# A change to a kernel

A Trainium2 kernel in raw Bass. Each change is traced through the code before it is run; then its result is given, and at the end why.

## The inputs

From the reference program:

~~~python
D_MODEL = 1024
BATCH = 1
SEQ = 256
DEPTH = 4
N_MIXERS = 3
N_LAYERS_A = (DEPTH + 2) // 3
N_LAYERS_B = (DEPTH + 1) // 3
N_LAYERS_C = DEPTH // 3
HEAD_DIM = 64
ROT_DIM = HEAD_DIM // 4
ROPE_THETA = 500000.0
NORM_EPS = 1e-6
NEG_INF = -1e30
Q_BLOCK = 128
DIFF_HEADS = D_MODEL // (2 * HEAD_DIM)
DIFF_QK_WIDTH = DIFF_HEADS * 2 * HEAD_DIM
DIFF_V_DIM = 2 * HEAD_DIM
DIFF_SUBLN_EPS = 1e-5
MOBA_HEADS = D_MODEL // HEAD_DIM
MOBA_BLOCK = 256
MOBA_TOPK = 3
NSA_HEADS = D_MODEL // HEAD_DIM
NSA_GROUPS = NSA_HEADS // 4
NSA_REP = NSA_HEADS // NSA_GROUPS
NSA_Q_BLOCK = 64
CMP_LEN = 32
CMP_STRIDE = 16
CMP_HIDDEN = 4 * HEAD_DIM
SLC_BLOCK = 64
SLC_TOPK = 16
WINDOW = 512
FORCED_SCORE = 1e9
NSA_KV_WIDTH = NSA_GROUPS * HEAD_DIM
NSA_IN_WIDTH = NSA_HEADS * HEAD_DIM + 6 * NSA_KV_WIDTH + 3 * NSA_HEADS
D_FF = 2816
DEPTH_2 = 2
RET_HEADS = D_MODEL // 128
RET_QK_DIM = 64
RET_V_DIM = 128
RET_QK = RET_HEADS * RET_QK_DIM
RET_V = RET_HEADS * RET_V_DIM
CHUNK = 128
N_MOD = 6
def setup_inputs(seed=0):
    out = dict(first_inputs(seed))
    for name, value in second_inputs(seed + 1).items():
        if name != "x":
            out[name + "_2"] = value
    return out
def setup_inputs(seed=0):
    import zlib
    import numpy as np
    out = dict(_drawn_inputs(seed))
    spreads = {}
    factors = {'b_ada_2': 8.0, 'norm1_2': 8.0, 'pool_scale_2': 8.0, 'norm2_2': 8.0, 'final_norm_2': 2.869}
    for name, (base, spread) in spreads.items():
        noise = np.random.default_rng([zlib.crc32(name.encode()), seed]).standard_normal(out[name].shape)
        drawn = base * np.exp(spread * noise) if base else spread * noise
        out[name] = jnp.asarray(drawn.astype(out[name].dtype))
    for name, factor in factors.items():
        out[name] = (out[name] * factor).astype(out[name].dtype)
    return out
~~~

## The kernel

This version passes the check below. Parts that the changes do not touch are left out, as marked.

~~~python
import math
from contextlib import ExitStack
import numpy as np
import concourse.bass as bass
from concourse import mybir
F32 = mybir.dt.float32
F32R = mybir.dt.float32r
BF16 = mybir.dt.bfloat16
ALU = mybir.AluOpType
ACT = mybir.ActivationFunctionType
AX = mybir.AxisListType
P = 128
D = 1024
S = 256
KC = D // P
FF = 2816
FC = FF // P
JP = FC // 2
TW = 2048
NRAW = 4
# ... lines 21 to 24 left out
def shape_constants():
    q, k = np.arange(P)[:, None], np.arange(P)[None, :]
    causal = np.where(k <= q, 0.0, NEG).astype(np.float32)
    mask = np.concatenate([causal, np.zeros((P, P), np.float32), causal], 1)
    pos = np.arange(S)
    cend = np.arange(15) * 16 + 31
    cmask = np.where(cend[None, :] <= pos[:, None], 0.0, NEG).astype(np.float32)
    cmask = cmask.reshape(2, P, 15).transpose(1, 0, 2).reshape(P, 30)
    rowv = (pos >= 31).astype(np.float32).reshape(2, P).T
    bm = np.zeros((P, 4), np.float32)
    for h in range(4):
        bm[32 * h:32 * h + 15, h] = 1.0
    def rope(theta, half):
        f = (np.float32(theta) ** (-np.arange(half, dtype=np.float32) / np.float32(half))).astype(np.float32)
        a = pos.astype(np.float32)[:, None] * f[None, :]
        return [np.asarray(g(a), np.float32).reshape(2, P, half).transpose(1, 0, 2).reshape(P, 2 * half)
                for g in (np.cos, np.sin)]
    c8, s8 = rope(500000.0, 8)
    c32, s32 = rope(10000.0, 32)
    small = np.concatenate([np.eye(P, dtype=np.float32), mask, cmask, rowv, bm, c8, s8, c32, s32], 1)
    decay = np.zeros((P, 8, 384), np.float64)
    for h in range(8):
        g = 1.0 - 2.0 ** (-5.0 - h)
        m = np.arange(P)[:, None]
        n = np.arange(S)[None, :]
        decay[:, h, 0:256] = np.where(n >= m, g ** np.maximum(n - m, 0), 0.0)
        decay[:, h, 256:384] = decay[:, h, 0:128]
    decay = (decay * SCALE).astype(np.float32).reshape(P, 3072)
    pool = np.zeros((4, S, S), np.float64)
    for g, w in enumerate((2, 4, 8, 16)):
# ... lines 55 to 58 left out
    pool = pool.astype(np.float32).reshape(4, 2, P, S).transpose(2, 0, 1, 3).reshape(P, 2048)
    return np.ascontiguousarray(small), decay, np.ascontiguousarray(pool)
# ... lines 61 to 73 left out
BLOCKS = {"ffn": JP, "ffn2": JP, "diff": 6, "moba": 6, "nsa": 6, "mix2": 11}
MIX = ("diff", "moba", "nsa", "mix2")
FFN = ("ffn", "ffn2")
class Step:
    def __init__(self, k, kind, i, j=0, ada=()):
        self.k, self.kind, self.i, self.j, self.ada = k, kind, i, j, list(ada)
        self.t = {}
class Tile:
    def __init__(self, kind, loads, width=None, what=None, step=None):
        self.kind, self.loads, self.width, self.what, self.step = kind, loads, width, what, step
class Gain:
    def __init__(self, i, src, rows, free, after):
        self.buf, self.turn, self.src, self.rows, self.free, self.after = i % 4, i // 4 + 1, src, rows, free, after
def build(nc, a, out, mods):
    ctx = ExitStack()
    with ctx:
        def sb(name, shape, dt=F32, where=ctx):
            return where.enter_context(nc.sbuf_tensor(name, shape, dt))
        def sem(name):
            return ctx.enter_context(nc.semaphore(name))
        RAW = [sb(f"RAW{i}", [P, TW]) for i in range(NRAW)]
        HI = [sb(f"HI{i}", [P, HW], F32R) for i in range(NSPLIT)]
        LO = [sb(f"LO{i}", [P, HW], F32R) for i in range(NSPLIT)]
        XH = sb("XH", [P, KC, S], F32R)
        XL = sb("XL", [P, KC, S], F32R)
        H = sb("H", [P, 2, D])
# ... lines 100 to 107 left out
        GC = sb("GC", [P, 2, KC])
# ... lines 109 to 114 left out
        ident = cst("ident")
        blocks = [(l, b) for l in range(2) for b in range(12)]
        mixers = [("diff", 0), ("moba", 0), ("nsa", 0), ("diff", 1)]
        steps = []
        for i in range(4):
            steps.append(Step(len(steps), "ffn", i, 0, blocks[6 * i:6 * i + 3]))
            steps.append(Step(len(steps), mixers[i][0], i, mixers[i][1]))
            steps.append(Step(len(steps), "ffn", i, 1, blocks[6 * i + 3:6 * i + 6]))
        for l in range(2):
            steps.append(Step(len(steps), "mix2", l, l))
            steps.append(Step(len(steps), "ffn2", l, l))
        NK = len(steps)
        for st in steps:
            st.fold = st.kind not in ("mix2", "ffn2")
        def before(k, per):
            return sum(per.get(st.kind, 0) for st in steps[:k])
        plan = []
# ... lines 132 to 142 stand in the diff
                plan.append(Tile("w", [(lambda r: r[:, :].rearrange("p (c n) -> p c n", c=2),
                                        w[r0:r0 + 256, :].rearrange("(c p) n -> p c n", p=P))], HW, None, st))
        def tile_cols(w, c0, nw, half, st, kind="w", what=None):
            plan.append(Tile(kind, [(lambda r: r[:, 0:4 * nw].rearrange("p (c n) -> p c n", c=4),
                                     w[half * 512:(half + 1) * 512, c0:c0 + nw].rearrange("(c p) n -> p c n", p=P))],
                             2 * nw, what, st))
        def tiles_proj(w, st):
            for c0, nw in blocks_of(WIDTH[st.kind]):
                tile_cols(w, c0, nw, 0, st)
                tile_cols(w, c0, nw, 1, st)
        def tiles_ffn(w_in, w_out, st):
            for jp in range(JP):
                tile_ffn_in(w_in, jp, 0, st)
                tile_ffn_in(w_in, jp, 1, st)
                if 1 <= jp <= 6 and (jp - 1) // 2 < len(st.ada):
                    q, half = (jp - 1) // 2, (jp - 1) % 2
                    l, blk = st.ada[q]
                    tile_cols(a["w_ada_2"][l], blk * 512, 512, half, st, "ada", (q, half))
            tile_rows(w_out, st)
        for st in steps:
            if st.kind == "ffn":
                tiles_ffn(a["ffn_w_in"][st.i, st.j], a["ffn_w_out"][st.i, st.j], st)
            elif st.kind == "ffn2":
                tiles_ffn(a["w_ffn_in_2"][st.i], a["w_ffn_out_2"][st.i], st)
            elif st.kind == "mix2":
                tiles_proj(a["w_in_2"][st.i], st)
                for name in ("w_pool_o_2", "w_ret_o_2", "w_out_2"):
                    tile_rows(a[name][st.i], st)
            else:
                tiles_proj(a[f"{st.kind}_w_in"][st.j], st)
                if st.kind == "nsa":
                    for kv in range(2):
                        for h in range(2):
                            plan.append(Tile("raw", [(lambda r: r[:, :].rearrange("p (c n) -> p c n", c=8),
                                                      a["nsa_cmp_w1"][st.j, kv, h * 1024:(h + 1) * 1024, :]
                                                      .rearrange("(c p) n -> p c n", p=P))], None, None, st))
                tile_rows(a[f"{st.kind}_w_out"][st.j], st)
        split_of, landings, ada_n, raw_n = [], [0] * NRAW, 0, 0
        raws = []
        for i, t in enumerate(plan):
            t.i, t.buf = i, i % NRAW
            landings[t.buf] += 16 * len(t.loads)
            t.landed = landings[t.buf]
            if t.kind == "w":
                t.n0 = len(split_of)
                split_of += [(t, 0), (t, 1)]
            elif t.kind == "ada":
                t.n0, ada_n = ada_n, ada_n + 1
            else:
                t.n0, raw_n = raw_n, raw_n + 1
                raws.append(t)
        NS = len(split_of)
        def gains_at(n):
            st = split_of[n][0].step
            if not st.fold or n >= st.w0 + 4 * BLOCKS[st.kind]:
                return None
            k2 = (n - st.w0) % 4
            return [GC[:, st.k % 2, 2 * k2 + c:2 * k2 + c + 1] for c in range(2)]
        for st in steps:
            mine = [t.n0 for t in plan if t.step is st and t.kind == "w"]
            st.w0, st.w1 = mine[0], mine[-1] + 2
# ... lines 204 to 210 stand in the diff
        s_cs = sem("s_cs")
        s_nw = sem("s_nw")
        s_mixw = sem("s_mixw")
        s_b = [sem(f"s_b{i}") for i in range(2)]
        s_mods = sem("s_mods")
        s_out = sem("s_out")
        s_hi = sem("s_hi")
        s_lo = sem("s_lo")
        s_used = sem("s_used")
        s_rawu = sem("s_rawu")
        s_ada = sem("s_ada")
        s_adm = sem("s_adm")
        s_row = sem("s_row")
        s_end0 = sem("s_end0")
        s_sq = sem("s_sq")
        s_y = sem("s_y")
# ... lines 227 to 305 left out
        for k in range(NK + 1):
# ... lines 307 to 310 left out
            b.fold = k < NK and steps[k].fold
            b.coef = 0.5 if k > 0 and steps[k - 1].kind == "ffn" else 1.0
            b.at = dict(n)
            b.na = 2 if b.add == "normed" else 0
            if b.na and not b.fold:
# ... lines 316 to 322 left out
            n["v"] += b.na
            n["h"] += 4 if b.add else 0
            n["pw"] += 2 + b.na
            n["pv"] += 2
            n["u"] += 0 if b.fold else 4
            n["m"] += 0 if b.fold else 4
            n["rg"] += 1 if b.mod else 0
            n["fl"] += 4 if k < NK else 0
            b.after = dict(n)
            bounds.append(b)
        ng = a["norm_g"]
        gains, freed = [], [None] * 4
        def gain(src, rows=1, after=None):
            i = len(gains)
            g = Gain(i, src.partition_broadcast(P) if rows == 1 else src, rows, freed[i % 4], after)
            freed[i % 4] = "open"
            gains.append(g)
# ... lines 340 to 346 stand in the diff
            else:
                l = steps[b.k].i
                w, r = (("norm1_2", 0) if steps[b.k].kind == "mix2" else ("norm2_2", 3))
                ready = 16 * sum(len(x.ada) for x in steps[:b.k - 1])
                b.g = gain(a[w][l])
                b.sc = gain(mods[l, (r + 1) * D:(r + 2) * D], after=(s_mods, ready))
                b.sh = gain(mods[l, r * D:(r + 1) * D])
            freed[b.g.buf] = (s_u, b.after["u"])
            if b.mod:
                freed[b.sc.buf] = (s_rg, b.after["rg"])
                freed[b.sh.buf] = (s_m, b.after["m"])
        def gain_of_add(b, st):
            if st.kind == "ffn":
                b.g1 = gain(ng[st.i, 1 if st.j == 0 else 5, :])
            elif st.kind in ("mix2", "ffn2"):
                b.g1 = gain(mods[st.i, (5 if st.kind == "ffn2" else 2) * D:][0:D])
            else:
                b.g1 = gain(ng[st.i, 3, :])
            freed[b.g1.buf] = (s_y, b.after["y"])
        gains_for(bounds[0])
        for st in steps:
            st.bands = []
            if st.kind == "mix2":
                st.bands = [gain(a["band"][:, q * D:(q + 1) * D], rows=P) for q in range(2)]
                for q, g in enumerate(st.bands):
                    freed[g.buf] = (s_pb, before(st.k, {"mix2": 4}) + 2 * q + 2)
            gain_of_add(bounds[st.k + 1], st)
            gains_for(bounds[st.k + 1])
        for st in steps:
# ... lines 376 to 378 left out
            with ph:
# ... lines 380 to 386 left out
                elif st.kind in ("diff", "moba"):
# ... lines 388 to 401 left out
                elif st.kind == "nsa":
# ... lines 403 to 407 left out
                    x["KC"] = sb(f"KC{k}", [P, 4, 2, 16], F32, ph)
# ... lines 409 to 445 left out
        signals = {
            "sg": {"ffn": JP, "ffn2": JP}, "af": {"ffn": JP, "ffn2": JP},
            "ah": {"ffn": JP, "ffn2": JP}, "al": {"ffn": JP, "ffn2": JP}, "tf": {"ffn": JP, "ffn2": JP},
            "ada": {"ffn": 24}, "adm": {"ffn": 3}, "row": {"ffn": 3}, "mods": {"ffn": 48},
            "b0": {"ffn": 32}, "b1": {"ffn": 16},
# ... lines 451 to 461 left out
            "pb": {"mix2": 4}, "pl": {"mix2": 4}, "pg": {"mix2": 4}, "ph": {"mix2": 4}, "pll": {"mix2": 4},
            "pe0": {"mix2": 2}, "pd": {"mix2": 2}, "gt": {"mix2": 4}, "gm": {"mix2": 4},
            "wf": {"mix2": 4}, "wh": {"mix2": 4}, "wl": {"mix2": 4},
        }
        for st in steps:
            st.c = {name: before(st.k, per) for name, per in signals.items()}
        def stats_of(k, t):
            c = (k % 2) * 16 + 8 * t
            return [ST[:, c + j:c + j + 1] for j in range(8)]
        def part(x, h):
            return x[:, h * 512:(h + 1) * 512]
        def root_of(st, t):
            b = bounds[st.k]
            return stats_of(st.k, t)[7], b.at["pw"] + b.na + t + 1
        def end_token(st, t):
            return (s_end0, st.k + 1) if t == 0 else (s_used, st.w1)
# ... lines 478 to 485 stand in the diff
                    if old.kind == "w":
                        e.wait_ge(s_lo, old.n0 + 2)
                    elif old.kind == "ada":
# ... lines 489 to 496 stand in the diff
            e.wait_ge(s_out, 32)
        @block.tensor
        def _(e):
            def taken(n):
                e.wait_ge(s_lo, n + 1)
                return n % NSPLIT
            def turn(dst, srcs):
                for c, v in enumerate(srcs):
                    i = e.transpose(dst[:, c * P:(c + 1) * P], v, ident)
                return i
            def flip(t, h, b, signal, rows=M):
                turn(ps[:, b, :], [rows[:, t, (4 * h + c) * P:(4 * h + c + 1) * P] for c in range(4)]).then_inc(signal, 1)
            def first_rows(k):
# ... lines 510 to 516 stand in the diff
            def last_hook(st, k, t, chunks):
                if (k, t) == (chunks - 2, 1) and bounds[st.k + 1].fold:
                    first_rows(st.k + 1)
            def tokens_by(n, k2, t, b, nw, xh, xl):
                s = n % NSPLIT
                if xh is not None:
                    e.wait_ge(s_xh, xh)
                for c in range(2):
                    k = 2 * k2 + c
                    for q in (HI, LO):
                        e.matmul(ps[:, b + t, 0:nw], XH[:, k, t * P:(t + 1) * P], q[s][:, c * nw:(c + 1) * nw],
                                 start=(k == 0 and q is HI), stop=False)
                if xl is not None:
                    e.wait_ge(s_xl, xl)
                for c in range(2):
                    k = 2 * k2 + c
                    i = e.matmul(ps[:, b + t, 0:nw], XL[:, k, t * P:(t + 1) * P], HI[s][:, c * nw:(c + 1) * nw],
                                 start=False, stop=(k == 7))
                return i
            def first_block(st, nw):
                b = bounds[st.k]
# ... lines 538 to 544 stand in the diff
                        e.wait_ge(s_xl, fl + 1 + h)
                        flip(1, h, h, s_fl, H if st.fold else M)
                for k2 in range(4):
                    if st.fold and k2 == 3:
                        second_rows()
                    taken(st.w0 + k2)
                    tokens_by(st.w0 + k2, k2, 0, 2, nw, fl + 1 + k2 // 2, fl + 1 + k2 // 2)
                if not st.fold:
                    second_rows()
                for k2 in range(4):
                    tokens_by(st.w0 + k2, k2, 1, 2, nw, fl + 3 + k2 // 2, fl + 3 + k2 // 2).then_inc(s_used, 1)
            def later_block(st, n, nw):
                b = 2 * ((n + 1) % 2)
                if n >= 2:
                    e.wait_ge(s_cp, st.c["cp"] + n - 1)
                for k2 in range(4):
                    w = st.w0 + 4 * n + k2
# ... lines 562 to 565 left out
            def rows_by(w, th, tl, chunks, groups, ready, hook, end0):
                k0 = 0
                for size in groups:
                    for t in range(2):
                        for k in range(k0, k0 + size):
# ... lines 571 to 582 left out
                            elif k == chunks - 1:
# ... lines 584 to 588 left out
            def ffn(st):
# ... lines 590 to 610 left out
                def ready(k, t):
                    if (k, t) == (0, 0):
                        e.wait_ge(s_al, c["al"] + JP - 1)
                    elif (k, t) == (FC - 2, 0):
                        e.wait_ge(s_al, c["al"] + JP)
                def hook(k, t):
# ... lines 617 to 619 left out
                    if t == 1 and k in (4, 8, 12) and k // 4 - 1 < len(st.ada):
# ... lines 621 to 624 left out
                        elif q == 2:
# ... lines 626 to 634 left out
            def scores(st, i, q, k, decay=False):
                b = 2 * (i % 2)
                for j in range(2):
                    if decay:
                        ops = ((0, 256, k(j, 0, 128), q(j, 0, 256)), (256, 128, k(j, 128, 128), q(j, 128, 128)))
                    else:
                        ops = ((0, 128, q(j, 0, 128), k(j, 0, 128)), (128, 256, q(j, 128, 128), k(j, 0, 256)))
                    masked = not decay
                    for m, (c0, nw, x, y) in enumerate(ops):
                        o = e.matmul(ps[:, b + j, c0:c0 + nw], x, y, start=not (masked and m), stop=not masked,
                                     skip_group_check=masked)
                if masked:
                    IB, MB = st.t["IB"], st.t["MB"]
                    if i == 0:
                        e.wait_ge(s_mk, st.c["mk"] + 1)
                    for j in range(2):
                        for c0 in (0, 256):
# ... lines 652 to 659 stand in the diff
                if i >= 1:
                    e.wait_ge(s_pt, st.c["pt"] + i)
                for j in range(nj):
                    o = turn(ps[:, 4 + j, :], [SB[:, i % 3, j, c * P:(c + 1) * P] for c in range(3)])
                o.then_inc(s_pf, 1)
            def outputs(st, i, src, u, b, nj, dv, v):
                for j in range(nj):
                    for t in range(2):
                        for kt in range(t + 1):
                            c0 = (0, 128, 256)[t + kt]
                            o = e.matmul(ps[:, b, (t * nj + j) * dv:(t * nj + j + 1) * dv], src[:, u, j, c0:c0 + P],
                                         v(j, kt), start=(kt == 0), stop=(kt == t))
                o.then_inc(s_mix, 1)
            def rows_of_outputs(st, w, hook, end0):
                def ready(k, t):
                    if k % 4 == 0:
                        e.wait_ge(s_ol, st.c["ol"] + 2 * (k // 4) + t + 1)
# ... lines 677 to 684 left out
            def turns_of_qk(st, n):
                TM = st.t["TM"]
                e.wait_ge(s_rt, st.c["rt"] + n + 1)
                turned_block(st, n, [TM[:, t, n * 512 + c * P:n * 512 + (c + 1) * P] for t in range(2) for c in range(4)])
            def softmax_attention(st):
# ... lines 690 to 692 left out
                def row(X, i):
                    return lambda j, c0, n: X[64 * j:64 * j + 64, i, c0:c0 + n]
# ... lines 695 to 702 left out
                clock()
# ... lines 704 to 734 left out
            def nsa(st):
                c, x = st.c, st.t
                TM, QT, KSW, DT, E, HS, HK, HV, KC, VB, PC, PTC = (x[v] for v in (
                    "TM", "QT", "KSW", "DT", "E", "HS", "HK", "HV", "KC", "VB", "PC", "PTC"))
# ... lines 739 to 741 left out
                for n, (_, nw) in enumerate(blocks_of(2608)):
# ... lines 743 to 748 left out
                    elif n == 3:
                        doubled(2, 0)
                        doubled(3, 1)
                    elif n == 4:
                        doubled(4, 0)
                    elif n == 5:
# ... lines 755 to 757 left out
                for kv in range(2):
                    for h in range(2):
                        r = raws[2 * kv + h]
                        e.wait_ge(s_raw[r.buf], r.landed)
                        for q in range(8):
                            cc = 8 * h + q
                            i = e.matmul(ps[0:60, kv, 0:256], E[:, kv, cc].rearrange("p g n -> p (g n)"),
                                         RAW[r.buf][:, q * 256:(q + 1) * 256], start=(cc == 0), stop=(cc == 15))
                        i.then_inc(s_rawu, 1)
                def q_row(i):
                    return lambda j, c0, w: QT[64 * j:64 * j + 64, i % 8, c0:c0 + w]
                def k_row(i):
                    return lambda j, c0, w: KSW[64 * j:64 * j + 64, i // 8, (i % 8) // 2, c0:c0 + w]
                def value(i):
                    c0 = (1792, 2304)[i // 8] + ((i % 8) // 2) * 64
                    return lambda j, kt: TM[:, kt, c0:c0 + 64]
# ... lines 774 to 795 left out
                for t in range(2):
                    for hp in range(8):
                        c0 = (t * 8 + hp) * 32
                        i = e.matmul(ps[:, 5, c0:c0 + 32], QT[:, hp, t * P:(t + 1) * P],
                                     KC[:, hp // 2].rearrange("p u n -> p (u n)"), start=True, stop=True)
                i.then_inc(s_cs2, 1)
                e.wait_ge(s_vb, 4)
                clock()
# ... lines 804 to 849 left out
            def mix2(st):
                c, x = st.c, st.t
                TQ, QT, KT, VV, PI, PL, WG = (x[v] for v in ("TQ", "QT", "KT", "VV", "PI", "PL", "WG"))
# ... lines 853 to 862 left out
                for g in range(4):
                    band = st.bands[g // 2]
                    if g % 2 == 0:
                        e.wait_ge(s_g[band.buf], 16 * band.turn)
                    bd = G[band.buf][:, (g % 2) * 512:(g % 2) * 512 + 512]
# ... lines 868 to 879 left out
                def row(X, i):
                    return lambda j, c0, n: X[64 * j:64 * j + 64, i, c0:c0 + n]
# ... lines 882 to 901 left out
                            e.wait_ge(s_gm, c["gm"] + h + 1)
                            flip(0, h, h, s_wf)
                rows_of_outputs(st, st.w0 + 48, beside, s_pe0)
                def both(k, t):
                    if k == 0 and t == 0:
                        e.wait_ge(s_gt, c["gt"] + 2)
                    if k % 4 == 0:
                        e.wait_ge(s_wl, c["wl"] + 2 * t + k // 4 + 1)
                def second(k, t):
                    if (k, t) == (1, 0):
                        for h in range(2):
                            e.wait_ge(s_gm, c["gm"] + 3 + h)
                            flip(1, h, 2 + h, s_wf)
                rows_by(st.w0 + 56, lambda k, t: XH[:, k, t * P:(t + 1) * P], lambda k, t: XL[:, k, t * P:(t + 1) * P],
                        8, [4, 4], both, second, s_end0)
            for st in steps:
                b = bounds[st.k]
# ... lines 919 to 924 stand in the diff
                        flip(0, h, h, s_fl)
                if st.kind in FFN:
                    ffn(st)
                elif st.kind == "nsa":
                    nsa(st)
                elif st.kind == "mix2":
                    mix2(st)
                else:
                    diff_or_moba(st)
        @block.scalar
        def _(e):
            made, squares = [0], [0]
            squared, signalled = [None, None], {s_sq.name: 0, s_eq.name: 0}
            e.dma_start(CST[:, :], a["small"]).then_inc(s_cst, 16)
# ... lines 939 to 945 stand in the diff
                    g = gains_at(n)
                    if g is None:
                        e.activation(HI[n % NSPLIT][:, 0:t.width], RAW[t.buf][:, h * t.width:(h + 1) * t.width],
                                     ACT.Copy).then_inc(s_hi, 1)
                        continue
                    if n == t.step.w0:
                        e.wait_ge(s_gc, 16 * (t.step.k + 1))
                    w = t.width // 2
                    for c in range(2):
                        i = e.activation(HI[n % NSPLIT][:, c * w:(c + 1) * w],
                                         RAW[t.buf][:, h * t.width + c * w:h * t.width + (c + 1) * w], ACT.Copy, scale=g[c])
                    i.then_inc(s_hi, 1)
                made[0] = max(made[0], min(upto, NS))
            def square(src, total, scale, signal):
                u = squares[0] % 2
                squares[0] += 1
# ... lines 962 to 965 left out
                e.activation(JUNK[:, u * 512:u * 512 + src.shape[1]], src, ACT.Square, scale=scale,
                             accum_out=total).then_inc(signal, 1)
            def high(t, h, b, turned, n, signal):
                e.wait_ge(turned, n)
                e.activation(XH[:, 4 * h:4 * h + 4, t * P:(t + 1) * P], ps[:, b, :].rearrange("p (c n) -> p c n", n=P),
                             ACT.Copy).then_inc(signal, 1)
            def phase(st):
                if st.k > 0:
                    e.wait_ge(s_used, steps[st.k - 1].w1)
                    if steps[st.k - 1].ada:
                        e.wait_ge(s_mods, st.c["mods"])
            def output_squares(b, t):
                s0, s1 = stats_of(b.k, t)[:2]
                e.wait_ge(*end_token(steps[b.k - 1], t))
                square(ps[:, 4 + 2 * t, :], s0, D ** -0.5, s_sq)
                e.wait_ge(s_y, b.at["y"] + 2 * t + 1)
                square(ps[:, 5 + 2 * t, :], s1, D ** -0.5, s_sq)
# ... lines 983 to 989 stand in the diff
            def folded(b):
                w = steps[b.k].w0
                if b.add is not None:
                    output_squares(b, 0)
                    split(w + 4)
                for h in range(2):
                    high(0, h, h, s_fl, b.at["fl"] + h + 1, s_xh)
                if b.add is not None:
                    output_squares(b, 1)
                    split(w + 5)
                else:
                    split(4)
                row_squares(b, 0)
            def modulated(b):
                w = steps[b.k].w0 if b.k < NK else NS
                if b.add == "normed":
# ... lines 1006 to 1018 left out
            def second_rows(st):
# ... lines 1020 to 1023 left out
                if st.fold:
                    row_squares(b, 1)
            def ffn(st):
# ... lines 1027 to 1033 left out
                for jp in range(JP):
# ... lines 1035 to 1045 left out
                    if st.fold:
# ... lines 1047 to 1055 left out
            def copy_out(st, n, dst, b, nw, func=ACT.Copy):
                e.wait_ge(s_used, st.w0 + 4 * n + 4)
                if st.fold:
                    for t in range(2):
                        r, at = root_of(st, t)
                        e.wait_ge(s_pw, at)
                        i = e.activation(dst[:, t], ps[:, b + t, 0:nw], func, scale=r)
                    i.then_inc(s_cp, 1)
                else:
                    e.activation(dst, ps[:, b:b + 2, 0:nw], func).then_inc(s_cp, 1)
# ... lines 1066 to 1073 left out
            def exps(st, i):
# ... lines 1075 to 1079 left out
                for j in range(2):
                    for t, (c0, c1) in enumerate(((0, 128), (128, 384))):
                        o = e.activation(X[:, j, c0:c1], Y[:, j, c0:c1], ACT.Exp, bias=NM[:, i, t, j:j + 1], scale=SCALE,
# ... lines 1083 to 1132 left out
            def nsa(st):
                c, x = st.c, st.t
                TM, QT, KSW, XC, GS, HS, HK, HV, KC, PC, PTC = (x[v] for v in (
                    "TM", "QT", "KSW", "XC", "GS", "HS", "HK", "HV", "KC", "PC", "PTC"))
# ... lines 1137 to 1139 left out
                for n, (c0, nw) in enumerate(blocks_of(2608)):
                    if n >= 1:
                        split(min(st.w0 + 4 * n + 9, st.w0 + 24))
                    copy_out(st, n, TM[:, :, c0:c0 + nw], 2 * ((n + 1) % 2), nw)
                    if n in (1, 2):
                        turned_out(st, n - 1, QT[:, 4 * (n - 1):4 * n, :])
                    elif n == 3:
                        turned_out(st, 2, XC[:, 0])
                        turned_out(st, 3, XC[:, 1])
                    elif n >= 4:
# ... lines 1150 to 1167 left out
                for u in range(2):
                    e.activation(KC[64 * u:64 * u + 64, :, u, 0:15],
# ... lines 1170 to 1173 left out
                for i in range(16):
# ... lines 1175 to 1182 left out
                    elif i == 3:
# ... lines 1184 to 1188 left out
            def mix2(st):
                c, x = st.c, st.t
                TQ, QT, KT, VV, GW, PI, GA, PL, PSC = (x[v] for v in ("TQ", "QT", "KT", "VV", "GW", "PI", "GA", "PL", "PSC"))
                phase(st)
                second_rows(st)
                for n in range(11):
                    if n >= 1:
                        split(st.w0 + 4 * n + 9)
                    if n < 2:
                        dst, func = TQ[:, n], ACT.Copy
                    elif n < 4:
                        dst, func = VV[:, :, (n - 2) * 512:(n - 1) * 512], ACT.Copy
                    elif n < 6:
                        dst, func = GW[:, :, (n - 4) * 512:(n - 3) * 512], ACT.Silu
                    elif n == 6:
                        dst, func = PI[:, :, :], ACT.Copy
                    else:
                        dst, func = GA[:, :, (n - 7) * 512:(n - 6) * 512], ACT.Sigmoid
                    copy_out(st, n, dst, 2 * ((n + 1) % 2), 512, func)
# ... lines 1208 to 1230 left out
            for st in steps:
                folded(bounds[st.k]) if st.fold else modulated(bounds[st.k])
                {"ffn": ffn, "ffn2": ffn, "nsa": nsa, "mix2": mix2}.get(st.kind, diff_or_moba)(st)
            modulated(bounds[NK])
        @block.vector
        def _(e):
            at = [0, 0]
            def split(upto):
                while at[0] < len(plan):
                    t = plan[at[0]]
                    if t.kind == "w":
# ... lines 1242 to 1246 left out
                        if g is None:
                            e.tensor_tensor(LO[n % NSPLIT][:, 0:w], RAW[t.buf][:, at[1] * w:(at[1] + 1) * w],
                                            HI[n % NSPLIT][:, 0:w].bitcast(F32), ALU.subtract).then_inc(s_lo, 1)
                        else:
                            w2 = w // 2
                            for c in range(2):
                                i = e.scalar_tensor_tensor(
                                    out=LO[n % NSPLIT][:, c * w2:(c + 1) * w2],
                                    in0=RAW[t.buf][:, at[1] * w + c * w2:at[1] * w + (c + 1) * w2], scalar=g[c],
# ... lines 1256 to 1265 left out
            def ada_tile(t):
# ... lines 1267 to 1272 left out
                e.wait_ge(s_raw[t.buf], t.landed)
                for c in range(4):
                    kc = 4 * half + c
                    src = RAW[t.buf][:, c * 512:(c + 1) * 512]
                    if kc == 0:
                        e.tensor_scalar(A, src, CS[:, kc:kc + 1], None, ALU.mult).then_inc(s_ada, 1)
                    else:
                        e.wait_ge(s_ada, 4 * t.n0 + c)
                        e.scalar_tensor_tensor(out=A, in0=src, scalar=CS[:, kc:kc + 1], in1=A, op0=ALU.mult, op1=ALU.add
# ... lines 1282 to 1291 left out
            def by_gain(b, t):
                s0, s1, v = stats_of(b.k, t)[:3]
                e.wait_ge(s_g[b.g1.buf], 16 * b.g1.turn)
                e.wait_ge(*end_token(steps[b.k - 1], t))
                for h in (1, 0):
                    if h == 0:
                        e.wait_ge(s_sq, b.f_sq[t] + 1)
                    e.scalar_tensor_tensor(out=part(M[:, t, :], h), in0=ps[:, 4 + 2 * t + h, :], scalar=b.coef,
                                           in1=part(G[b.g1.buf], h), op0=ALU.mult, op1=ALU.mult).then_inc(s_y, 1)
                e.wait_ge(s_sq, b.f_sq[t] + 2)
                e.tensor_scalar(v, s0, s1, 1e-6, ALU.add, ALU.add).then_inc(s_v, 1)
            def added(b, t):
# ... lines 1304 to 1306 left out
                for h in range(2):
                    e.scalar_tensor_tensor(out=part(H[:, t, :], h), in0=part(M[:, t, :], h), scalar=r,
                                           in1=part(H[:, t, :], h), op0=ALU.mult, op1=ALU.add).then_inc(s_h, 1)
            def gated(b, t, h):
                if h == 0:
                    e.wait_ge(s_g[b.g1.buf], 16 * b.g1.turn)
                    e.wait_ge(*end_token(steps[b.k - 1], t))
                e.tensor_tensor(part(M[:, t, :], h), ps[:, 4 + 2 * t + h, :], part(G[b.g1.buf], h), ALU.mult
                                ).then_inc(s_y, 1)
                e.wait_ge(s_y, b.at["y"] + 2 * t + h + 1)
                e.tensor_tensor(part(H[:, t, :], h), part(H[:, t, :], h), part(M[:, t, :], h), ALU.add).then_inc(s_h, 1)
            def modulated(b):
                k, n = b.k, b.at
                w = steps[k].w0 if k < NK else NS
                if b.mod:
                    e.wait_ge(s_g[b.g.buf], 16 * b.g.turn)
                    e.wait_ge(s_g[b.sc.buf], 16 * b.sc.turn)
                    e.scalar_tensor_tensor(out=G[b.g.buf][:, :], in0=G[b.sc.buf][:, :], scalar=1.0, in1=G[b.g.buf][:, :],
                                           op0=ALU.add, op1=ALU.mult).then_inc(s_rg, 1)
                for t in range(2):
# ... lines 1327 to 1340 left out
                    for h in range(2):
                        e.wait_ge(s_h, n["h"] + 2 * t + h + 1)
                        if t == 0 and h == 0:
                            if b.mod:
                                e.wait_ge(s_rg, n["rg"] + 1)
                            else:
                                e.wait_ge(s_g[b.g.buf], 16 * b.g.turn)
                        e.tensor_tensor(part(M[:, t, :], h), part(H[:, t, :], h), part(G[b.g.buf], h), ALU.mult
# ... lines 1349 to 1353 left out
                    if b.mod and t == 0:
                        e.wait_ge(s_g[b.sh.buf], 16 * b.sh.turn)
                    for h in range(2):
                        e.wait_ge(s_u, n["u"] + 2 * t + h + 1)
                        m = part(M[:, t, :], h)
                        if b.mod:
                            e.scalar_tensor_tensor(out=m, in0=m, scalar=r2, in1=part(G[b.sh.buf], h),
# ... lines 1361 to 1382 left out
            def ffn(st):
# ... lines 1384 to 1390 left out
                for jp in range(JP):
# ... lines 1392 to 1399 left out
                    if st.fold:
# ... lines 1401 to 1414 left out
            def rotate(st, n, v, half, cos, sin):
                nh = v.shape[2]
# ... lines 1417 to 1425 left out
                for j, (x, f) in enumerate(((x1, cb), (x2, sb_), (x2, cb), (x1, sb_))):
# ... lines 1427 to 1449 left out
            def projected(st, n, TM, c0, w):
                if n >= 1:
                    split(min(st.w0 + 4 * n + 9, st.w0 + 24) if st.kind == "nsa" else st.w0 + 4 * n + 9)
                if w:
                    rotate(st, n, TM[:, :, c0:c0 + w].rearrange("p t (h d) -> p t h d", d=64), 8, cst("c8"), cst("s8"))
            def diff(st):
                c, x = st.c, st.t
                TM, SB, SM, RC, CF, LM, LS, SGN = (x[v] for v in ("TM", "SB", "SM", "RC", "CF", "LM", "LS", "SGN"))
# ... lines 1458 to 1482 left out
                for i in range(8):
# ... lines 1484 to 1491 left out
                    for t, (c0, c1) in enumerate(((0, 128), (128, 384))):
                        o = e.scalar_tensor_tensor(out=X[:, 0, c0:c1], in0=X[:, 1, c0:c1], scalar=CF[:, i, t:t + 1],
                                                   in1=X[:, 0, c0:c1], op0=ALU.mult, op1=ALU.add)
# ... lines 1495 to 1527 left out
            def nsa(st):
                c, x = st.c, st.t
                TM, XC, E, KC, HV, VB, PC, MC, SC, CC, CG, TP, RC, GS = (x[v] for v in (
                    "TM", "XC", "E", "KC", "HV", "VB", "PC", "MC", "SC", "CC", "CG", "TP", "RC", "GS"))
                phase(st)
                e.memset(KC[:, :, :, :], 0.0).then_inc(s_z, 1)
                e.memset(HV[:, :, :, :, :], 0.0).then_inc(s_z, 1)
                second_rows(st)
                for n, (c0, nw) in enumerate(blocks_of(2608)):
                    projected(st, n, TM, c0, (512, 512, 256, 256, 256, 0)[n])
                    if n == 4:
                        e.wait_ge(s_nw, 96)
                        e.wait_ge(s_tn, c["tn"] + 8)
                        for kv in range(2):
                            for odd in range(2):
                                hs = slice(64 * odd, 64 * odd + 64)
                                for w in range(2):
                                    src = XC[hs, kv].rearrange("p g (n s) -> p g n s", s=16)[:, :, w:w + 15, odd:16:2] \
# ... lines 1546 to 1548 left out
                                    e.tensor_tensor(E[hs, kv, 8 * w:8 * w + 8], src, pos, ALU.add).then_inc(s_e, 1)
# ... lines 1550 to 1585 left out
                def compressed(i):
# ... lines 1587 to 1590 left out
                    elif i == 1:
# ... lines 1592 to 1600 left out
                    elif 8 <= i < 12:
# ... lines 1602 to 1624 left out
            def mix2(st):
                c, x = st.c, st.t
                TQ, SB, DEC, PSC, GW, GA = (x[v] for v in ("TQ", "SB", "DEC", "PSC", "GW", "GA"))
# ... lines 1628 to 1692 left out
                split(st.w1 + 2)
            e.wait_ge(s_cst, 16)
            for st in steps:
                folded(bounds[st.k]) if st.fold else modulated(bounds[st.k])
                {"ffn": ffn, "ffn2": ffn, "diff": diff, "moba": moba, "nsa": nsa, "mix2": mix2}[st.kind](st)
            modulated(bounds[NK])
        @block.gpsimd
        def _(e):
            e.memset(NH[:, :], -0.5).then_inc(s_const, 1)
            e.memset(ONE[:, :], 1.0).then_inc(s_const, 1)
            def load(g):
                if g.free is not None:
                    e.wait_ge(*g.free)
                if g.after is not None:
                    e.wait_ge(*g.after)
                e.dma_start(G[g.buf][:, :], g.src).then_inc(s_g[g.buf], 16)
# ... lines 1709 to 1716 stand in the diff
                    columns(b)
                    return
                load(b.g)
                if b.mod:
                    load(b.sc)
                    load(b.sh)
            def root(r, v, n=1):
                e.tensor_tensor(r, v, NH[:, 0:n], ALU.pow).then_inc(s_pw, 1)
            def modulated(b):
                if b.add == "normed":
                    for t in range(2):
                        v, r = stats_of(b.k, t)[2:4]
                        e.wait_ge(s_v, b.at["v"] + t + 1)
                        root(r, v)
                        v2, r2 = stats_of(b.k, t)[6:8]
                        e.wait_ge(s_pv, b.at["pv"] + t + 1)
# ... lines 1733 to 1738 left out
            def folded(b):
                if b.add is not None:
                    for t in range(2):
                        _, _, v, r, _, _, _, _ = stats_of(b.k, t)
                        e.wait_ge(s_v, b.at["v"] + t + 1)
                        root(r, v)
                for t in range(2):
                    _, _, _, _, n0, n1, v2, r2 = stats_of(b.k, t)
# ... lines 1747 to 1755 left out
            def ffn(st):
                ROW = st.t["ROW"]
                load_for(bounds[st.k + 1])
                for q, (l, blk) in enumerate(st.ada):
# ... lines 1760 to 1762 left out
                    elif q == 2:
# ... lines 1764 to 1783 left out
            def nsa(st):
                TM, DT = st.t["TM"], st.t["DT"]
                load_for(bounds[st.k + 1])
                for q, (c0, u, n) in enumerate(((1024, 0, 2), (1280, 1, 2), (1536, 0, 3), (2048, 1, 4))):
# ... lines 1788 to 1790 left out
                    for t in range(2):
                        e.tensor_copy(DT[:, u, t].rearrange("p (g u d) -> p g u d", g=4, u=2),
                                      TM[:, t, c0:c0 + 256].rearrange("p (g d) -> p g d", g=4)
                                      .unsqueeze(2).to_broadcast([P, 4, 2, 64])).then_inc(s_dt, 1)
            def mix2(st):
# ... lines 1796 to 1801 left out
                e.dma_start(x["PSC"][:, :], a["pool_scale_2"][st.i].rearrange("(g o) -> o g", g=4),
                            allow_slow_non_contiguous=True).then_inc(s_mixw, 16)
# ... lines 1804 to 1808 left out
            e.dma_start(CS[:, :], a["c_2"][0, :].rearrange("(k p) -> p k", p=P), allow_slow_non_contiguous=True
# ... lines 1810 to 1812 left out
            for kv in range(2):
                e.dma_start(W2[:, kv], a["nsa_cmp_w2"][0, kv].rearrange("(c p) d -> p c d", p=P)).then_inc(s_nw, 16)
                e.dma_start(PE2[:, kv], a["nsa_cmp_pe"][0, kv].rearrange("(c l) d -> (l d) c", l=2),
                            allow_slow_non_contiguous=True).then_inc(s_nw, 16)
            for st in steps:
                if st.k > 0:
                    folded(bounds[st.k]) if st.fold else modulated(bounds[st.k])
                {"ffn": ffn, "ffn2": ffn, "diff": diff, "moba": moba, "nsa": nsa, "mix2": mix2}[st.kind](st)
            modulated(bounds[NK])
            e.wait_ge(s_mods, 16 * sum(len(st.ada) for st in steps))
_INS = ["x", "norm_g", "ffn_w_in", "ffn_w_out", "diff_w_in", "diff_w_out", "diff_lambda", "diff_subln",
        "moba_w_in", "moba_w_out", "nsa_w_in", "nsa_w_out", "nsa_cmp_pe", "nsa_cmp_w1", "nsa_cmp_w2",
        "c_2", "w_ada_2", "b_ada_2", "norm1_2", "w_in_2", "w_ret_o_2", "w_pool_grp_2", "pool_scale_2",
        "w_pool_o_2", "w_out_2", "norm2_2", "w_ffn_in_2", "w_ffn_out_2", "final_norm_2"]
def kernel(**inputs):
    import concourse.bacc as _bacc
    from concourse.bass_utils import run_bass_kernel_spmd as _run
    nc = _bacc.Bacc("TRN2", target_bir_lowering=False, num_devices=1)
    arrays, args = {}, {}
    for name in _INS:
        v = np.ascontiguousarray(inputs[name])
        arrays[f"in_{name}"] = v
        args[name] = nc.dram_tensor(f"in_{name}", v.shape, mybir.dt.from_np(v.dtype), kind="ExternalInput").ap()
# ... lines 1836 to 1841 stand in the diff
    r = _run(nc, [arrays], core_ids=[0])
    return r.results[0]["out_0"]
~~~

## The check

Each version is built for the chip and then run in the instruction-level simulator with its race detector on. The run must end, and the outputs must be finite and agree with the reference within bounds. A version can fail by a data race, a semaphore race, a deadlock, NaN or inf, wrong values, a read of memory that it has not written, or a refusal by the build. The simulator fills memory that was never written with NaN and refuses most reads of bytes that still belong to an earlier tile.

## Change 1, to the kernel above

~~~diff
--- before.py
+++ after.py
@@ -132,11 +132,12 @@
         def tile_ffn_in(w, jp, half, st):
             src = w[half * 512:(half + 1) * 512, :].rearrange("(c p) n -> p c n", p=P)
             loads = []
-            for gu in range(2):
-                def dst(r, gu=gu):
-                    return r[:, :].rearrange("p (c g n) -> p c g n", c=4, g=2)[:, :, gu, :]
-                c0 = gu * FF + jp * 256
-                loads.append((dst, src[:, :, c0:c0 + 256]))
+            for ch in ((0, 2), (2, 4)) if not plan else ((0, 4),):
+                for gu in range(2):
+                    def dst(r, gu=gu, ch=ch):
+                        return r[:, :].rearrange("p (c g n) -> p c g n", c=4, g=2)[:, ch[0]:ch[1], gu, :]
+                    c0 = gu * FF + jp * 256
+                    loads.append((dst, src[:, ch[0]:ch[1], c0:c0 + 256]))
             plan.append(Tile("w", loads, HW, None, st))
         def tile_rows(w, st):
             for r0 in range(0, w.shape[0], 256):
@@ -204,7 +205,7 @@
         s_raw = [sem(f"s_raw{i}") for i in range(NRAW)]
         s_g = [sem(f"s_g{i}") for i in range(4)]
         s_gc = sem("s_gc")
-        s_h0 = sem("s_h0")
+        s_h0 = [sem(f"s_h0{t}") for t in range(2)]
         s_cst = sem("s_cst")
         s_const = sem("s_const")
         s_c = sem("s_c")
@@ -340,7 +341,7 @@
             return g
         def gains_for(b):
             if b.fold:
-                b.col = ng[steps[b.k].i, 2 if steps[b.k].kind != "ffn" else 0 if steps[b.k].j == 0 else 4, :]
+                b.col = a["norm_g_columns"][steps[b.k].i, 2 if steps[b.k].kind != "ffn" else 0 if steps[b.k].j == 0 else 4]
                 return
             if b.k == NK:
                 b.g = gain(a["final_norm_2"])
@@ -478,8 +479,9 @@
         block = ctx.enter_context(nc.Block())
         @block.sync
         def _(e):
-            for t in range(2):
-                e.dma_start(H[:, t, :], a["x"][0, t * P:(t + 1) * P, :]).then_inc(s_h0, 16)
+            def rows_of_x(t):
+                e.dma_start(H[:, t, :], a["x"][0, t * P:(t + 1) * P, :]).then_inc(s_h0[t], 16)
+            rows_of_x(0)
             for t in plan:
                 if t.i >= NRAW:
                     old = plan[t.i - NRAW]
@@ -489,8 +491,10 @@
                         e.wait_ge(s_ada, 4 * old.n0 + 4)
                     else:
                         e.wait_ge(s_rawu, old.n0 + 1)
-                for dst, src in t.loads:
+                for n, (dst, src) in enumerate(t.loads):
                     e.dma_start(dst(RAW[t.buf]), src).then_inc(s_raw[t.buf], 16)
+                    if t.i == 0 and n == 3:
+                        rows_of_x(1)
             for t in range(2):
                 e.wait_ge(s_m, bounds[NK].at["m"] + 2 * t + 2)
                 e.dma_start(out[0, t * P:(t + 1) * P, :], M[:, t, :]).then_inc(s_out, 16)
@@ -510,7 +514,7 @@
                 b = bounds[k]
                 for h in range(2):
                     if k == 0:
-                        e.wait_ge(s_h0, 32)
+                        e.wait_ge(s_h0[0], 16)
                     else:
                         e.wait_ge(s_h, b.at["h"] + 1 + h)
                     flip(0, h, h, s_fl, H)
@@ -538,7 +542,9 @@
                 fl = b.at["fl"]
                 def second_rows():
                     for h in range(2):
-                        if st.fold and st.k > 0:
+                        if st.k == 0:
+                            e.wait_ge(s_h0[1], 16)
+                        elif st.fold:
                             e.wait_ge(s_h, b.at["h"] + 3 + h)
                         elif not st.fold:
                             e.wait_ge(s_m, b.at["m"] + 3 + h)
@@ -652,8 +658,8 @@
                             o = e.matmul(ps[:, b + j, c0:c0 + P], IB[:, :], MB[:, :], start=False, stop=True,
                                          skip_group_check=True)
                 o.then_inc(s_sc, 1)
-            def clock():
-                for _ in range(4):
+            def clock(n=4):
+                for _ in range(n):
                     e.matmul(ps[:, 7, 0:384], ident, cst("mask"), start=True, stop=True)
             def probs_turned(st, i, nj):
                 SB = st.t["SB"]
@@ -919,6 +925,7 @@
                 if st.k == 0:
                     e.wait_ge(s_cst, 16)
                     first_rows(0)
+                    clock(2)
                 if not st.fold:
                     for h in range(2):
                         e.wait_ge(s_m, b.at["m"] + 1 + h)
@@ -939,7 +946,9 @@
             def split(upto):
                 for n in range(made[0], min(upto, NS)):
                     t, h = split_of[n]
-                    if h == 0:
+                    if t.i == 0:
+                        e.wait_ge(s_raw[t.buf], 32 * (h + 1))
+                    elif h == 0:
                         e.wait_ge(s_raw[t.buf], t.landed)
                     if n >= NSPLIT:
                         e.wait_ge(s_used, n - NSPLIT + 1)
@@ -983,7 +992,7 @@
             def row_squares(b, t):
                 for h, total in enumerate(stats_of(b.k, t)[4:6]):
                     if b.k == 0:
-                        e.wait_ge(s_h0, 32)
+                        e.wait_ge(s_h0[t], 16)
                     else:
                         e.wait_ge(s_h, b.at["h"] + 2 * t + h + 1)
                     square(part(H[:, t, :], h), total, D ** -0.5, s_sq)
@@ -1709,8 +1718,7 @@
             def columns(b):
                 if b.k >= 2:
                     e.wait_ge(s_used, steps[b.k - 1].w0)
-                e.dma_start(GC[:, b.k % 2, :], b.col.rearrange("(k p) -> p k", p=P), allow_slow_non_contiguous=True
-                            ).then_inc(s_gc, 16)
+                e.dma_start(GC[:, b.k % 2, :], b.col).then_inc(s_gc, 16)
             def load_for(b):
                 load(b.g1)
                 if b.fold:
@@ -1836,6 +1844,9 @@
     for name, v in zip(("small", "decay", "band"), shape_constants()):
         arrays[f"in_{name}"] = v
         args[name] = nc.dram_tensor(f"in_{name}", v.shape, F32, kind="ExternalInput").ap()
+    v = np.ascontiguousarray(arrays["in_norm_g"].reshape(4, 6, KC, P).transpose(0, 1, 3, 2))
+    arrays["in_norm_g_columns"] = v
+    args["norm_g_columns"] = nc.dram_tensor("in_norm_g_columns", v.shape, F32, kind="ExternalInput").ap()
     out = nc.dram_tensor("out_0", (1, S, D), F32, kind="ExternalOutput").ap()
     mods = nc.dram_tensor("mods", (2, 6 * D), F32, kind="Internal").ap()
     build(nc, args, out, mods)
~~~

### Trace

1. The hunks, in order.
   - `tile_ffn_in`: while `plan` is empty, the tile gets four loads instead of two, split by row chunk `ch` and by `gu`. This touches `RAW[0]`, `landings[0]` and `s_raw[0]`.
   - `s_h0` becomes a list of two semaphores.
   - `b.col` comes from a new DRAM input `norm_g_columns`.
   - Sync queue: `rows_of_x(0)` goes first, and `rows_of_x(1)` goes after the fourth load of tile 0.
   - TensorE `first_rows` waits on `s_h0[0]`; `second_rows` at k = 0 waits on `s_h0[1]`.
   - `clock(n=4)` takes a count, and `clock(2)` is added after `first_rows(0)`: PSUM bank 7.
   - ScalarE `split`: for tile 0, `s_raw[t.buf]` is awaited at `32 * (h + 1)`.
   - `row_squares` waits on `s_h0[t]`.
   - `columns`: a plain DMA into `GC`. The host builds the transposed array.

2. Shapes of the first tile. `ch` is (0,2) then (2,4), `gu` is 0 then 1. The destination `r.rearrange("p (c g n) -> p c g n", c=4, g=2)[:, ch[0]:ch[1], gu, :]` has n = 2048/8 = 256, so it is [128, 2, 256]. The source `src[:, ch[0]:ch[1], c0:c0 + 256]` is [128, 2, 256]. Both default arguments bind `gu` and `ch` at definition, so no late closure is left. The ternary is evaluated once, before the append, so only plan entry 0 has four loads. Every later tile uses (0,4), which is the old shape.

3. Does half h of the split match chunk pair h? ScalarE reads `RAW[t.buf][:, h * t.width + ...]`, and the four activations over n = 0 and 1 cover four runs of half a width. A chunk c occupies columns 512c to 512c+511. With TW = 2048 and two halves per tile, the width is 1024: half 0 is columns 0 to 1023, chunks 0 and 1, written by loads 0 and 1. Half 1 is columns 1024 to 2047, loads 2 and 3. The geometry fits.

4. Counts. `landings[t.buf] += 16 * len(t.loads)` gives 64 for tile 0. Tile 4 reuses buffer 0 with 64 + 32 = 96 if it has two loads. Later waits use `t.landed`, so they move with it. Sync reloads buffer 0 only after `e.wait_ge(s_lo, old.n0 + 2)`, so tile 4 cannot add to the count before both halves are split. These totals are consistent.

5. Now the intermediate value. Sync issues, with no wait between them, loads 0, 1, 2 and 3, each `.then_inc(s_raw[t.buf], 16)`, all on `s_raw[0]`. The n = 0 split waits for 32. Can 32 be reached without loads 0 and 1 both having landed? The Trainium skill's DMA page says that a DMA runs on up to 16 engines that finish independently, each posting +1, and that completion is not FIFO per issuing engine. It gives this very case: two in-flight DMAs sharing one semaphore let a later one's early completions fill the count. Here each load has 128 partitions, so k = 16. A possible sum is 16 (load 0) + 12 (load 1) + 4 (load 2) = 32, with four engines of load 1 still writing. The value 64 for h = 1 is the full total and is safe. The value 32 is not.

6. Does something else order the n = 0 read behind loads 0 and 1? The ScalarE path at k = 0 is `folded`: `high(0, h, h, s_fl, ...)` twice, then `split(4)`. `s_fl` comes from `flip` on H after `s_h0[0]` reached 16, which covers only `rows_of_x(0)`, a DMA on another semaphore issued before the loads. `s_gc` covers the GC columns only. No wait names loads 0 and 1 separately. So the read of `RAW[0]` columns 0 to 1023 rests on a count that increments of four DMAs can meet.

7. Could the kernel already lean on such partial counts? `s_gc` is awaited at `16 * (t.step.k + 1)` and may look like one. In `load_for`, `columns` for step k+1 is issued from the body of step k. For k > 0, that body follows gpsimd's `folded(bounds[k])`, whose roots need squares that ScalarE makes after splitting past `w0`, hence after the `s_gc` wait. The call for k = 0 is in left-out lines. `s_g` is one semaphore per buffer, and `s_b` is a pair. `s_out` and `s_nw` are awaited at their totals. None of these printed waits shows a partial count over several DMAs in flight being accepted.

8. `s_h0`. `rows_of_x(t)` increments `s_h0[t]` by 16, once each, and waits are 16. `first_rows` reads rows 0 after `s_h0[0]`. `second_rows` reads `H[:, 1]` after `s_h0[1]`. `row_squares(b, t)` waits on its own t. The new chain `if st.k == 0 / elif st.fold / elif not st.fold` keeps the old branches for k > 0. Whether a left-out line still names `s_h0` cannot be seen. Sync sends `rows_of_x(1)` with no wait, so no cycle arises.

9. `clock(2)`. It writes bank 7, columns 0 to 383, from `ident` and `mask`, after `e.wait_ge(s_cst, 16)`. At k = 0 no earlier reader of bank 7 exists. The flips use banks 0 and 1, and the first block uses banks 2 and 3. A later use of bank 7 by TensorE is in program order, and each clock matmul is a complete start/stop group. It closes.

10. `norm_g_columns`. `reshape(4, 6, KC, P).transpose(0, 1, 3, 2)` gives [4, 6, 128, 8] with element [p, k] = g[128k + p], the same as the removed `rearrange("(k p) -> p k")`. Indexing by two integers gives [128, 8], which matches `GC[:, b.k % 2, :]`. The data is in `arrays` under `in_norm_g_columns`, the tensor's name. The last dim is contiguous, so the slow flag is no longer needed.

11. Weighing. The shapes, the GC layout, the H semaphores and bank 7 hold. One fault remains: the wait for 32 on `s_raw[0]` while four DMAs, 64 increments, are in flight on it. Which increments meet it is not fixed, whatever the timing. The stale read of `RAW[0]` is its consequence and depends on the schedule, while the ambiguous wait exists on every schedule. A semaphore race on `s_raw[0]` is the forecast. The remaining doubt is whether the detector treats same-queue DMAs as ordered.

Verdict before the run: it fails with a semaphore race (chance of passing: 27 in 100).

### Result

The version failed with a semaphore race.

~~~text
SemaphoreRace: Activation (I-16249) waits for semaphore $100 s_raw0 >= 32, which can be met by SP (I-53) (incremented it to 16), SP (I-54) (incremented it to 32) and also by SP (I-55) (incremented it to 48), SP (I-56) (incremented it to 64): on hardware the wait may pass after either.
~~~

## Trying a fix

Steps 5 and 11 found this: Activation's s_raw0 >= 32 is the h = 0 wait of `32 * (h + 1)`, and SP I-53 to I-56 are tile 0's four loads. Loads 0 and 1 need their own semaphore, and tile 0 must add only 32 to `landings`.

~~~diff
--- before.py
+++ after.py
@@ -183,5 +183,5 @@
         for i, t in enumerate(plan):
             t.i, t.buf = i, i % NRAW
-            landings[t.buf] += 16 * len(t.loads)
+            landings[t.buf] += 16 * min(len(t.loads), 2)
             t.landed = landings[t.buf]
             if t.kind == "w":
@@ -205,4 +205,5 @@
         s_raw = [sem(f"s_raw{i}") for i in range(NRAW)]
         s_g = [sem(f"s_g{i}") for i in range(4)]
+        s_rawtop = sem("s_rawtop")
         s_gc = sem("s_gc")
         s_h0 = [sem(f"s_h0{t}") for t in range(2)]
@@ -493,5 +494,5 @@
                         e.wait_ge(s_rawu, old.n0 + 1)
                 for n, (dst, src) in enumerate(t.loads):
-                    e.dma_start(dst(RAW[t.buf]), src).then_inc(s_raw[t.buf], 16)
+                    e.dma_start(dst(RAW[t.buf]), src).then_inc(s_rawtop if t.i == 0 and n < 2 else s_raw[t.buf], 16)
                     if t.i == 0 and n == 3:
                         rows_of_x(1)
@@ -948,5 +949,5 @@
                     t, h = split_of[n]
                     if t.i == 0:
-                        e.wait_ge(s_raw[t.buf], 32 * (h + 1))
+                        e.wait_ge(s_raw[t.buf] if h else s_rawtop, 32)
                     elif h == 0:
                         e.wait_ge(s_raw[t.buf], t.landed)
~~~

Each half of tile 0 now waits for the full 32 of its own two loads. Later totals on `s_raw[0]` start from 32, which `min(len(t.loads), 2)` supplies; every other tile has one or two loads. The reload of buffer 0 still follows both halves through `s_lo`. The left-out VectorE wait likely goes through `s_hi`, which carries both waits on. One more semaphore is used, and a second fault could have been hidden, but a pass is likely. Chance of passing: 88 in 100.

The patched version passed the check.

The run confirms that the patched version passes the check; it was not run on a chip. The patch cures the fault: half 0 and half 1 each wait for all the increments of their own two loads, so the early start on half 0 stays, at the price of one more semaphore. That VectorE's wait likely goes through `s_hi` was a guess at left-out lines. No run tested the change's other hunks alone.

## Why change 1 failed

The deciding rule is in the Trainium skill's DMA page: completion is not FIFO per issuing engine, and only a full count says that the data has landed. Before the change, the split waited only for `t.landed`, the full total of tile 0's two loads.

A chip could read stale data as well: the same page reports stale reads when two DMAs in flight share one semaphore. ScalarE could split weights from columns 0 to 1023 that have not landed (not run on a chip).

The trace in hindsight. Step 5 decided it, with step 6 ruling out another order; its sum 16 + 12 + 4 = 32 holds.

The condition in step 4's "64 + 32 = 96 if it has two loads" does not hold: entries 0 to 3 are the four tiles of jp 0 and 1, and at jp = 1 an "ada" tile with one load follows. Tile 4 takes the count to 64 + 16 = 80 in the failing version and to 32 + 16 = 48 in the patched version. The verdict does not depend on it.

Step 7 says that `s_nw` is awaited at its total; the printed increments sum to 64 against a wait of 96, so that rested on left-out lines. In its account of `s_gc`, the load for step 1 is issued by the printed `load_for(bounds[st.k + 1])` in step 0's gpsimd `ffn` body; what orders it behind the wait for 16, or behind the load for step 0, is not printed. Step 3's width of 1024 rested on the left-out value of `HW`.

The message settles step 11's doubt for this wait: the increments of loads on the same queue are not taken as ordered.

To carry over. When a load is cut into several DMAs on one semaphore so that a consumer can start early, check whether each wait is for the full total of all increments in flight on it; a prefix of DMAs needs its own semaphore, unless the later increments are ordered after the wait or after the increments that it counts.
